# A change to a kernel

A Trainium2 kernel in Tile. Each change is traced through the code before it is run; then its result is given, and at the end why.

## The inputs

From the reference program:

~~~python
D_MODEL = 1024
BATCH = 1
SEQ = 2048
DEPTH = 1
DEC_BATCH = 8
DEC_SEQ = 8
PAST_LEN = 16384
PAGE_SIZE = 128
N_META = 16
CHUNK = 64
DN_HEADS = 4
DN_HEAD_DIM = 128
DN_WIDTH = DN_HEADS * DN_HEAD_DIM
CONV_W = 4
ML_HEADS = 4
ML_HEAD_DIM = 128
ML_WIDTH = ML_HEADS * ML_HEAD_DIM
S5_GROUP = 16
S5_WIDTH = 512
S5_GROUPS = S5_WIDTH // S5_GROUP
S5_STATE = 64
N_BRANCH = 3
EPS = 1e-6
NEG = -1e30
IN_SIZES = (3 * DN_WIDTH, DN_WIDTH, DN_HEADS, DN_HEADS,
            3 * ML_WIDTH, ML_WIDTH, ML_WIDTH, ML_HEADS, ML_HEADS,
            S5_WIDTH, S5_WIDTH, N_BRANCH * D_MODEL)
IN_COLS = 4 * DN_WIDTH + 2 * DN_HEADS + 5 * ML_WIDTH + 2 * ML_HEADS + 2 * S5_WIDTH + N_BRANCH * D_MODEL
kernel_name = 'hybrid_gdn_mlstm_s5_decode_step'
_first_inputs = setup_inputs
_narrow_inputs = setup_inputs
~~~

The reference program's inputs, by name, type and shape:

~~~text
x_prompt: float32 [1, 2048, 1024]
x_sample: float32 [8, 8, 1024]
state_dn_conv: float32 [1, 8, 3, 1536]
state_dn_s: float32 [1, 8, 4, 128, 128]
state_ml_c: float32 [1, 8, 4, 128, 128]
state_ml_n: float32 [1, 8, 4, 128]
state_ml_m: float32 [1, 8, 4]
state_s5_re: float32 [1, 8, 32, 64]
state_s5_im: float32 [1, 8, 32, 64]
meta_tokens: float32 [16, 1024]
norm_w: float32 [1, 1024]
w_in: float32 [1, 1024, 8720]
b_gate: float32 [1, 3072]
dn_conv_w: float32 [1, 4, 1536]
dn_a_log: float32 [1, 4]
dn_dt_bias: float32 [1, 4]
dn_norm_w: float32 [1, 128]
ml_bias_i: float32 [1, 4]
ml_bias_f: float32 [1, 4]
ml_norm_w: float32 [1, 128]
s5_lambda_re: float32 [1, 32, 64]
s5_lambda_im: float32 [1, 32, 64]
s5_log_dt: float32 [1, 32]
s5_b_re: float32 [1, 32, 64, 16]
s5_b_im: float32 [1, 32, 64, 16]
s5_c_re: float32 [1, 32, 16, 64]
s5_c_im: float32 [1, 32, 16, 64]
s5_d: float32 [1, 512]
s5_w_glu: float32 [1, 512, 512]
s5_b_glu: float32 [1, 512]
w_branch_dn: float32 [1, 512, 1024]
w_branch_ml: float32 [1, 512, 1024]
w_branch_s5: float32 [1, 512, 1024]
w_out: float32 [1, 1024, 1024]
final_norm_w: float32 [1024]
~~~

## The kernel

This version passes the check below. Parts that the changes do not touch are left out, as marked.

~~~python
import math
from contextlib import ExitStack
import numpy as np
import concourse.bass as bass
import concourse.tile as tile
from concourse import mybir
F32 = mybir.dt.float32
F32R = mybir.dt.float32r
AF = mybir.ActivationFunctionType
OP = mybir.AluOpType
AX = mybir.AxisListType
PSUM = bass.MemoryType.PSUM
# ... lines 13 to 19 left out
NTOK = N0 + 2048
P = 128
BLOCKS = (2, 3, 3, 3, 3, 2)
# ... lines 23 to 28 stand in the diff
    "z": (256, 4), "uc": (NTMAX * P, 2), "s5u": (TMAX, 2), "s5i": (TMAX, 2), "s5w": (512, 4),
}
GROUP = {
    "rX": "rows", "rE": "rows", "rD": "rows", "rW": "rows", "rC": "rows", "rM": "rows", "rH": "rows",
    "nacc": "acc", "nsq": "wide", "cacc": "wide", "zt": "wide", "zo": "wide", "fin": "wide", "mt": "wide",
    "macc": "wide", "ox": "wide", "s5g": "wide", "raw": "raw", "junk": "junk",
    "dneg": "ta", "mlew": "ta", "dndd": "tb", "mldd": "tb", "kd": "tc", "kw": "tc", "x": "td", "va": "td",
# ... lines 36 to 42 stand in the diff
V_NW, V_TAP, V_BG, V_DNN, V_MLN, V_S5D, V_BGLU, V_FN, V_RB, V_AL, V_LDT, V_LR, V_LI, NV = (
    0, 8, 56, 80, 81, 82, 86, 90, 98, 99, 100, 116, 132, 148)
C_ID, C_M, C_M0, C_SGN, C_AL, C_GA, C_DE, C_A, C_B, C_HM, C_RST, C_SEQ, NCON = (
# ... lines 46 to 73 left out
class Kernel:
    def __init__(self, ctx, tc, I, O):
        self.ctx, self.tc, self.nc, self.I, self.O = ctx, tc, tc.nc, I, O
        nc = tc.nc
        self.V, self.A, self.G, self.E = nc.vector, nc.scalar, nc.gpsimd, nc.tensor
# ... lines 79 to 82 left out
        self.wp = pool("weights", 2)
        self.tp = pool("temps", 2)
        self.sp = pool("small", 2)
# ... lines 86 to 91 stand in the diff
    def const(self, shape, dt=F32, name="c"):
        n = self.name(name)
        return self.cp.tile(list(shape), dt, name=n, tag=n)
    def unit(self, shape, dt=F32, name="u"):
        assert int(np.prod(shape[1:])) <= UNIT, shape
        t = self.gp.tile([P, UNIT], dt, name=self.name(name), tag="unit")
        n = int(np.prod(shape[1:]))
        v = t[:, 0:n]
        if len(shape) == 3:
            v = v.rearrange("p (a b) -> p a b", a=shape[1])
        elif len(shape) == 4:
            v = v.rearrange("p (a b c) -> p a b c", a=shape[1], b=shape[2])
        return v
    def temp(self, shape, tag, dt=F32):
        group = GROUP[tag]
        size, bufs = POOL[group]
        n = int(np.prod(shape[1:]))
        assert n <= size, (tag, shape)
        t = self.tp.tile([P, size], dt, name=self.name(tag), tag=group, bufs=bufs)
        v = t[:shape[0], 0:n]
        if len(shape) == 3:
            v = v.rearrange("p (a b) -> p a b", a=shape[1])
        elif len(shape) == 4:
            v = v.rearrange("p (a b c) -> p a b c", a=shape[1], b=shape[2])
        elif len(shape) == 5:
            v = v.rearrange("p (a b c d) -> p a b c d", a=shape[1], b=shape[2], c=shape[3])
        return v
    def small(self, shape, tag, dt=F32, bufs=2):
        return self.sp.tile(list(shape), dt, name=self.name(tag), tag=tag, bufs=bufs)
    def ps(self, shape):
        t = self.pr.tile([P, 512], F32, name=self.name("pr"), tag="pr")
        n = int(np.prod(shape[1:]))
        v = t[:shape[0], 0:n]
        if len(shape) == 3:
            v = v.rearrange("p (a b) -> p a b", a=shape[1])
        elif len(shape) == 4:
            v = v.rearrange("p (a b c) -> p a b c", a=shape[1], b=shape[2])
        return v
    def copy(self, eng, out, in_):
        if eng is self.A:
            return self.A.copy(out, in_)
        return eng.tensor_copy(out, in_)
    def act(self, out, in_, f, **k):
        return self.A.activation(out, in_, f, **k)
    def tt(self, eng, out, a, b, op):
        return eng.tensor_tensor(out, a, b, op=op)
    def ts(self, eng, out, a, s1, op0, s2=None, op1=None):
        if op1 is None:
            return eng.tensor_scalar(out, a, s1, None, op0=op0)
        return eng.tensor_scalar(out, a, s1, s2, op0=op0, op1=op1)
    def stt(self, out, a, s, b, op0, op1):
        return self.V.scalar_tensor_tensor(out, a, s, b, op0=op0, op1=op1)
    def mm(self, out, lhsT, rhs, start=True, stop=True, **k):
        return self.E.matmul(out, lhsT, rhs, start=start, stop=stop, **k)
# ... lines 146 to 157 left out
        if also_sqrt is not None:
            self.tt(self.V, also_sqrt, out, x, OP.mult)
    def weights(self, src, k0):
# ... lines 161 to 169 stand in the diff
        o = t[:, :T]
        for k in range(nk):
            if k % 4 == 0:
                h, l = self.weights(src, k)
            self.mm(o, h[:, k % 4], xh(k), start=k == 0, stop=False)
            self.mm(o, h[:, k % 4], xl(k), start=False, stop=False)
            self.mm(o, l[:, k % 4], xh(k), start=False, stop=k == nk - 1)
        return o
    def proj(self, cb):
        return self.product(self.I["wi"][cb], 8, lambda k: self.xh[k // 4][:, k % 4, :],
                            lambda k: self.xl[k // 4][:, k % 4, :], self.T)
    def setup(self):
        nc, I = self.nc, self.I
# ... lines 183 to 206 left out
        self.cbuf = [self.const([P, 12, 3]) for _ in range(2)]
        self.S = [self.const([P, NH, P]) for _ in range(2)]
        self.C = [self.const([P, NH, 129]) for _ in range(2)]
        self.mcar = [self.const([64, 1]) for _ in range(2)]
# ... lines 211 to 216 left out
    def block(self, b):
        self.b = b
        n0 = sum(BLOCKS[:b])
        self.tiles = []
        off = 0
        if b == 0:
            self.tiles.append((0, N0))
            off = N0
        for _ in range(BLOCKS[b]):
            self.tiles.append((off, P))
            off += P
        self.T = off
        self.nt = len(self.tiles)
        self.t0 = 0 if b == 0 else N0 + n0 * P
        self.first = b == 0
        self.last = b == len(BLOCKS) - 1
        self.p0 = N0 if self.first else 0
        self.segs = ([(0, 8, 8), (NS, 1, NM)] if self.first else []) + [(self.p0, BLOCKS[b], P)]
    def norm(self):
        T, V = self.T, self.V
        xt, acc = [], self.temp([P, TMAX], "nacc")
        xu = [self.unit([P, 4, T], name="xt") for _ in range(2)]
        for k in range(8):
            x = xu[k // 4][:, k % 4]
            self.nc.sync.dma_start(x, self.I["xt"][k, :, self.t0:self.t0 + T])
            sq = self.temp([P, TMAX], "nsq")
            if k == 0:
                self.act(acc[:, :T], x, AF.Square)
            else:
                self.act(sq[:, :T], x, AF.Square)
                self.tt(V, acc[:, :T], acc[:, :T], sq[:, :T], OP.add)
            xt.append(x)
        rb = self.rstd_row(acc)
        self.xh = [self.xp.tile([P, 4, TMAX], F32R, name=self.name("xh"), tag="xh", bufs=2)[:, :, :T] for _ in range(2)]
        self.xl = [self.xp.tile([P, 4, TMAX], F32R, name=self.name("xl"), tag="xl", bufs=2)[:, :, :T] for _ in range(2)]
        for k in range(8):
            self.stt(xt[k], xt[k], self.vec[:, V_NW + k:V_NW + k + 1], rb, OP.mult, OP.mult)
            self.A.copy(self.xh[k // 4][:, k % 4], xt[k])
            self.tt(V, self.xl[k // 4][:, k % 4], xt[k], self.xh[k // 4][:, k % 4], OP.subtract)
    def rstd_row(self, acc):
        T, V, nt = self.T, self.V, self.nt
        pc = self.ps([P, nt])
        for i, (o, n) in enumerate(self.tiles):
            self.mm(pc[:, i:i + 1], acc[:, o:o + P], self.ones[:, 0:1])
# ... lines 261 to 265 left out
        for i, (o, n) in enumerate(self.tiles):
            self.ts(V, dg[:, o:o + n], self.ident[:, :n], r[:, i:i + 1], OP.mult)
        rb = self.ps([P, T])
        self.mm(rb, self.ones, dg[:, :T])
        return rb
    def bc(self, src, c0, ns, L, p0, p1, at):
        v = src[p0:p1, c0:c0 + ns * L].rearrange("p (s l) -> p s l", s=ns)
        return v[:, :, at:at + 1].to_broadcast([p1 - p0, ns, L])
    def sv(self, t, c0, ns, L, p0, p1):
        return t[p0:p1, c0:c0 + ns * L].rearrange("p (s l) -> p s l", s=ns)
    def rows(self):
        T, V, A, b = self.T, self.V, self.A, self.b
        ps = self.product(self.I["ws"], 8, lambda k: self.xh[k // 4][:, k % 4, :],
                          lambda k: self.xl[k // 4][:, k % 4, :], T)
        R = lambda tag: self.temp([P, TMAX + 1], tag)
        X = R("rX")
        con = self.con
        self.act(X[:, :T], ps, AF.Identity, bias=self.rbias, scale=con[:, C_SGN:C_SGN + 1])
        e, d, w, acc = R("rE"), R("rD"), R("rW"), R("rC")
        u = X[0:64, :T]
# ... lines 286 to 301 left out
        for c0, ns, L in self.segs:
            if L == P:
                for s in range(ns):
                    c = c0 + s * P
# ... lines 306 to 309 left out
        self.copy(V, IG[32:64, :T], X[64:96, :T])
        M = R("rM")
# ... lines 312 to 334 left out
        if self.last:
# ... lines 336 to 338 left out
        self.tt(V, RS[32:64, :T], CS[32:64, :T], Mt[32:64], OP.subtract)
        for c0, ns, L in self.segs:
            o = self.sv(RS, c0, ns, L, 64, 96)
            i = self.sv(RS, c0, ns, L, 32, 64)
            if L == 8:
                self.tt(V, o, i, self.minit[32:64, :, None].to_broadcast([32, 8, 8]), OP.add)
            elif L == NM:
                self.ts(V, o, i, BIG, OP.add)
            else:
                self.tt(V, o, i, self.bc(M, c0, ns, L, 32, 64, 0), OP.add)
        igb = IG
        self.tt(V, igb[32:64, :T], IG[32:64, :T], CS[32:64, :T], OP.subtract)
        self.ts(V, X[0:32, :T], CS[0:32, :T], con[0:32, C_AL:C_AL + 1], OP.mult)
        self.ts(V, X[32:64, :T], igb[32:64, :T], con[32:64, C_AL:C_AL + 1], OP.mult)
        for c0, ns, L in self.segs:
            for p, src in ((0, CS), (32, RS)):
                o = self.sv(X, c0, ns, L, p, p + 32)
                self.stt(o, self.bc(src, c0, ns, L, p, p + 32, L - 1), con[p:p + 32, C_GA:C_GA + 1], o, OP.mult, OP.add)
        self.stt(X[32:64, :T], Mt[32:64], con[32:64, C_DE:C_DE + 1], X[32:64, :T], OP.mult, OP.add)
        nt = self.nt
        pc = self.ps([P, nt, P])
        for i, (o, n) in enumerate(self.tiles):
            self.tr(pc[:n, i, :], X[:, o:o + n])
        col = self.small([P, NTMAX, P], "col")
        self.col = col
        for i, (o, n) in enumerate(self.tiles):
            if n < P:
                self.G.memset(col[:, i], 0.0)
                self.A.copy(col[:n, i], pc[:n, i])
        f = 1 if self.first else 0
        self.A.copy(col[:, f:nt], pc[:, f:nt])
# ... lines 370 to 380 left out
        self.A.copy(hi, RS[0:96, :T])
        self.tt(V, lo, RS[0:96, :T], hi, OP.subtract)
        self.ts(V, lo, lo, con[0:96, C_B:C_B + 1], OP.mult)
        self.stt(lo, hi, con[0:96, C_A:C_A + 1], lo, OP.mult, OP.add)
        self.rx = self.unit([P, nt, 512], F32R, name="rx")
        for i, (o, n) in enumerate(self.tiles):
            v = self.rx[0:96, i, 0:4 * n].rearrange("p (h n) -> p h n", h=4)
            self.tt(V, v, LG[0:96, None, o:o + n].to_broadcast([96, 4, n]),
                    con[0:96, C_HM:C_HM + 4][:, :, None].to_broadcast([96, 4, n]), OP.mult)
    def spread(self, i, g):
        n = self.tiles[i][1]
        p = self.ps([P, 4 * n])
        self.mm(p, self.onesr[32 * g:32 * g + 32], self.rx[32 * g:32 * g + 32, i, 0:4 * n])
        return p.rearrange("p (h n) -> p h n", h=4)
    def dn_proj(self, n):
        T, b, p0 = self.T, self.b, self.p0
        ps = self.proj(CB_DN + n)
        raw = self.temp([P, TMAX + 32], "raw")
# ... lines 399 to 402 left out
        if self.first:
# ... lines 404 to 406 left out
            self.A.copy(rs[:, :, 3:11], ps[:, 0:NS].rearrange("p (s l) -> p s l", s=8))
            self.copy(self.G, self.scst[:, n], rs[:, :, 8:11])
            self.G.memset(raw[:, so:so + 3], 0.0)
            parts.append((acc[:, 0:NS].rearrange("p (s l) -> p s l", s=8), lambda j: rs[:, :, j:j + 8]))
# ... lines 411 to 413 left out
        self.A.copy(raw[:, so + 3:so + 3 + T - p1], ps[:, p1:T])
        parts.append((acc[:, p1:T], lambda j: raw[:, so + j:so + j + T - p1]))
        self.copy(self.G, self.cbuf[(b + 1) % 2][:, n], raw[:, so + T - p1:so + T - p1 + 3])
        self.act(acc[:, :T], ps, AF.Copy, scale=tap(3))
        for o, src in parts:
            for j in range(3):
                self.stt(o, src(j), tap(j), o, OP.mult, OP.add)
# ... lines 421 to 424 left out
    def dn_proj_all(self):
        self.dn = [self.unit([P, 4, self.T], name="dn") for _ in range(3)]
# ... lines 427 to 430 left out
        if self.last:
            self.nc.scalar.dma_start(self.O["p_conv"], self.cbuf[(self.b + 1) % 2])
    def dn_pre(self):
        V, A, nt = self.V, self.A, self.nt
# ... lines 435 to 439 left out
        for i, (o, n) in enumerate(self.tiles):
            for j, src in enumerate((q, k)):
                t = self.ps([n, 4, P])
                junk = self.temp([P, P], "junk")
                for h in range(4):
                    self.tr(t[:, h], src[:, h, o:o + n])
# ... lines 446 to 455 left out
        self.Pm = self.unit([P, nt, 4, P], name="P")
        self.At = self.unit([P, nt, 4, P], name="At")
        self.egl = []
        if self.first:
            self.G.memset(self.Pm[:, 0], 0.0)
        scr = self.scr_p
        for i, (o, n) in enumerate(self.tiles):
# ... lines 463 to 467 left out
            for h in range(4):
                self.stt(dd[:, h], g[:n, h], self.col[:n, i, h:h + 1], m[:n, :n], OP.subtract, OP.min)
            self.act(dd, dd, AF.Exp)
            qk = self.ps([n, 4, n])
            for h in range(4):
                self.mm(qk[:, h], k[:, h, o:o + n], q[:, h, o:o + n])
            kk = self.ps([n, 4, n])
            for h in range(4):
                self.mm(kk[:, h], k[:, h, o:o + n], k[:, h, o:o + n])
            self.tt(V, self.At[:n, i, :, :n], qk, dd, OP.mult)
            self.tt(self.G, dd, dd, self.a[:n, i, :, None].to_broadcast([n, 4, n]), OP.mult)
# ... lines 479 to 485 stand in the diff
                self.copy(V, e, eg[:, :, 7:NS:8])
            else:
                e = self.small([P, 4, 1], "egl", bufs=NTMAX + 2)
                self.copy(V, e, eg[:, :, n - 1:n])
            self.egl.append(e)
    def dn_inv(self):
        V, G, nt = self.V, self.G, self.nt
        n = 16 * nt
        Bm = self.unit([P, 32, 32], name="invP")
# ... lines 495 to 501 stand in the diff
            w = 32 - i
            t = tmp[:n, :i * w].rearrange("p (a b) -> p a b", a=i)
# ... lines 504 to 514 stand in the diff
        n = self.tiles[i][1]
        U = self.temp([P, 4, P], "U")
        G.memset(U, 0.0)
        sl = lambda bl: slice(bl * 32, bl * 32 + 32)
        hs = slice(4 * i, 4 * i + 4)
        for bl in range(4):
            self.copy(G, U[sl(bl), :, sl(bl)], self.UC[sl(bl), hs])
        if n < P:
            return U
        Pm = self.Pm[:, i]
# ... lines 525 to 527 left out
        for a in (0, 2):
            for h in range(4):
                self.mm(z[sl(a + 1), h], Pm[sl(a), h, sl(a + 1)], self.QC[sl(a), 4 * i + h], tile_position=(32 * a, 32 * a + 32))
# ... lines 531 to 533 left out
        for a in (0, 2):
            for h in range(4):
                self.mm(u[sl(a), h], Z[sl(a + 1), h, 0:32], self.UC[sl(a + 1), 4 * i + h], tile_position=(32 * a + 32, 32 * a))
        for h in range(4):
            self.mm(u[sl(1), h], self.UC[sl(1), 4 * i + h], Z[sl(1), h, 0:32], tile_position=(32, 32))
        for a in (0, 2):
            self.copy(A, U[sl(a), :, sl(a + 1)], u[sl(a)])
        G.memset(Q[0:32, :, 32:64], 0.0)
        self.copy(G, Q[0:32, :, 0:32], self.QC[sl(0), hs])
        self.copy(G, Q[32:64, :, 32:64], self.QC[sl(1), hs])
        self.copy(A, Q[32:64, :, 0:32], u[sl(1)])
        z2 = self.ps([P, 4, 64])
        for h in range(4):
            self.mm(z2[64:128, h], Pm[0:64, h, 64:128], Q[:, h, :], tile_position=(0, 64))
# ... lines 548 to 550 left out
        for h in range(4):
            self.mm(u2[0:64, h], Z2[64:128, h], U[64:128, h, 64:128], tile_position=(64, 0))
        self.copy(A, U[0:64, :, 64:128], u2[0:64])
        return U
    def tok(self, src, o, n):
        t = self.ps([n, 4, P])
        for h in range(4):
            self.tr(t[:, h], src[:, h, o:o + n])
        return t
    def b4(self, t, i, n):
        return t[:n, i, :, None].to_broadcast([n, 4, P])
    def dn_tile(self, i):
        V, A, G = self.V, self.A, self.G
        o, n = self.tiles[i]
        q, k, v = self.dn
        U = self.dn_merge(i)
# ... lines 567 to 574 left out
        else:
            ks = self.ps([n, 4, P])
            for h in range(4):
                self.mm(ks[:, h], k[:, h, o:o + n], S[:, h])
            for h in range(4):
                self.stt(x[:, h], ks[:, h], self.eg[:, i, h:h + 1], x[:, h], OP.mult, OP.add)
            self.tt(G, Sn, S, self.egl[i].to_broadcast([P, 4, P]), OP.mult)
        ut = self.ps([n, 4, P])
        for h in range(4):
            self.mm(ut[:, h], U[:n, h, :n], x[:n, h])
        self.tt(V, vw[:n], ut, self.b4(self.a, i, n), OP.mult)
        ot = self.ps([n, 4, P])
        if n < P:
            for h in range(4):
                self.mm(ot[:, h], self.At[:n, i, h, :n], vw[:n, h], start=True, stop=False, skip_group_check=True)
                self.mm(ot[:NS, h], qs[:, h], self.ident, start=False, stop=True, skip_group_check=True)
            self.dn_samples_out(kd, vw)
            su = self.ps([P, 4, P])
            for h in range(4):
                self.mm(su[:, h], kd[NS:n, h], vw[NS:n, h])
            self.A.copy(S, su)
        else:
            for h in range(4):
                self.mm(ot[:, h], q[:, h, o:o + n], S[:, h], start=True, stop=False)
                self.mm(ot[:, h], self.At[:, i, h], vw[:, h], start=False, stop=True)
            su = self.ps([P, 4, P])
            for h in range(4):
                self.mm(su[:, h], kd[:, h], vw[:, h])
            self.tt(V, Sn, Sn, su, OP.add)
            self.s_i = 1 - self.s_i
        self.store_raw(self.Pm, self.oss, i, ot, n)
    def store_raw(self, unit, ss, i, ot, n):
        self.A.copy(unit[:n, i], ot)
        junk = self.temp([P, P], "junk")
        for h in range(4):
            self.act(junk[:n], unit[:n, i, h], AF.Square, accum_out=ss[:n, i, h:h + 1])
    def dn_samples_in(self, x):
# ... lines 612 to 617 left out
        for h in range(4):
            for g in range(2):
                st = self.temp([P, 4, P], "st")
                self.nc.sync.dma_start(st, self.I["dns"][h, :, 4 * g:4 * g + 4])
                for s in range(4 * g, 4 * g + 4):
                    self.mm(pp[:, h, 16 * s:16 * s + 16], st[:, s - 4 * g], kq[:, h, s].rearrange("p a b -> p (a b)"))
# ... lines 624 to 626 left out
        for h in range(4):
            self.A.copy(ks[:, h].rearrange("p (s l) -> p s l", s=8), pv[:, h, :, 0])
            self.A.copy(qs[:, h].rearrange("p (s l) -> p s l", s=8), pv[:, h, :, 1])
# ... lines 630 to 635 left out
    def samples_update(self, h, states, out, left, right, decay):
        for g in range(2):
            q = slice(4 * g, 4 * g + 4)
# ... lines 639 to 641 left out
            sq = self.con[:NS, C_SEQ + 4 * g:C_SEQ + 4 * g + 4][:, :, None].to_broadcast([NS, 4, P])
            self.tt(self.V, e[:NS], right[:NS, h:h + 1, 0:P].to_broadcast([NS, 4, P]), sq, OP.mult)
            self.tt(self.G, st, st, decay[:, h, q, None].to_broadcast([P, 4, P]), OP.mult)
            su = self.ps([P, 4, P])
            self.mm(su, left[:NS, h], e[:NS])
# ... lines 647 to 659 left out
    def finish(self, raw, f, gate, scale, name):
        T = self.T
        for i, (o, n) in enumerate(self.tiles):
# ... lines 663 to 676 left out
        ps = self.proj(cb)
        t = self.temp([P, TMAX], "zt")[:, :self.T]
        self.act(t, ps, AF.Tanh, scale=0.5)
        self.stt(t, t, 1.0, ps, OP.add, OP.mult)
        return t
    def ml_proj_all(self):
        T = self.T
        self.ml = [self.unit([P, 4, T], name="ml") for _ in range(3)]
# ... lines 685 to 688 left out
    def ml_tile(self, i):
        V, A, G = self.V, self.A, self.G
# ... lines 691 to 702 left out
        for h in range(4):
            self.mm(qk[:, h], k[:, h, o:o + n], q[:, h, o:o + n])
# ... lines 705 to 709 left out
        A.copy(va[:n, :, 0:P], self.tok(v, o, n))
# ... lines 711 to 714 left out
        else:
            self.tt(G, Cn, C, ew[:, :, n - 1:n].to_broadcast([P, 4, 129]), OP.mult)
        for a in range(2):
            num = self.ps([n, 2, 129])
            for j in range(2):
                h = 2 * a + j
                if n < P:
                    self.mm(num[:, j], dd[:, h], va[:n, h], start=True, stop=False, skip_group_check=True)
                    self.mm(num[:NS, j, 0:P], nu[0][:, h], self.ident, start=False, stop=False, skip_group_check=True)
                    self.mm(num[:NS, j, P:P + 1], nu[1][:, h], self.ones[:, 0:1], start=False, stop=True, skip_group_check=True)
                else:
                    self.mm(num[:, j], q[:, h, o:o + n], C[:, h], start=True, stop=False)
                    self.mm(num[:, j], dd[:, h], va[:, h], start=False, stop=True)
            hs = slice(2 * a, 2 * a + 2)
            A.copy(self.mraw[:n, i, hs], num[:, :, 0:P])
            self.copy(V, self.mden[:n, i, hs], num[:, :, P])
# ... lines 731 to 735 left out
        for a in range(2):
            su = self.ps([P, 2, 129])
            for j in range(2):
                h = 2 * a + j
                r = slice(NS, n) if n < P else slice(0, n)
                self.mm(su[:, j], kw[r, h], va[r, h])
            hs = slice(2 * a, 2 * a + 2)
            if n < P:
                self.copy(V, C[:, hs], su)
            else:
                self.tt(V, Cn[:, hs], Cn[:, hs], su, OP.add)
        if n == P:
            self.c_i = 1 - self.c_i
    def ml_samples_in(self, ew):
        q = self.ml[0]
        pp = self.ps([P, 4, NS])
        for h in range(4):
            for g in range(2):
                st = self.temp([P, 4, P], "st")
                self.nc.sync.dma_start(st, self.I["mlc"][h, :, 4 * g:4 * g + 4])
                for s in range(4 * g, 4 * g + 4):
                    self.mm(pp[:, h, 8 * s:8 * s + 8], st[:, s - 4 * g], q[:, h, 8 * s:8 * s + 8])
        nu = self.temp([P, 4, NS], "Z")
        self.A.copy(nu, pp)
        qn = self.temp([P, 4, NS], "Z")
        for h in range(4):
            self.tt(self.V, qn[:, h].rearrange("p (s l) -> p s l", s=8), q[:, h, 0:NS].rearrange("p (s l) -> p s l", s=8),
                    self.mln[:, h, :, None].to_broadcast([P, 8, 8]), OP.mult)
        return nu, qn
    def ml_samples_out(self, ew, kw, va):
# ... lines 766 to 768 left out
        for h in range(4):
            self.samples_update(h, self.I["mlc"], self.O["s_mlc"], kw, va, cr)
            self.mm(pn[:, h], kw[:NS, h], self.con[:NS, C_SEQ:C_SEQ + 8])
# ... lines 772 to 777 left out
        ps = self.proj(CB_MLO + h)
        t = self.temp([P, TMAX], "zo")[:, :self.T]
        self.act(t, ps, AF.Tanh, scale=0.5)
        self.stt(t, t, 1.0, z, OP.add, OP.mult)
        return t
    def s5_setup(self):
        V, A, G, nc = self.V, self.A, self.G, self.nc
        sm = lambda s: self.const([P, 16], name=s)
        ldt, lr, li = (self.vec[:, c:c + 16] for c in (V_LDT, V_LR, V_LI))
        tt, ts = (lambda *a: self.tt(V, *a)), (lambda *a: self.ts(V, *a))
# ... lines 788 to 807 left out
        def cmul(o, a, b, shape):
            x, y, t2, t3 = (self.temp(shape, "s5m%d" % j) if len(shape) == 3 else self.small(shape, "s5c%d" % j, bufs=1)
# ... lines 810 to 812 left out
            tt(t2, a[0], b[1], OP.mult)
            tt(t3, a[1], b[0], OP.mult)
            tt(o[0], x, y, OP.subtract)
            tt(o[1], t2, t3, OP.add)
# ... lines 817 to 824 left out
        cmul(c2(4), c2(2), c2(2), [P, 16])
        self.s5A = c2(4)
        p1 = self.small([P, 2, 16], "s5p1", bufs=1)
        p2 = self.small([P, 2, 16], "s5p2", bufs=1)
        cmul((p1[:, 0], p1[:, 1]), (co, si), (co, si), [P, 16])
        cmul((p2[:, 0], p2[:, 1]), (p1[:, 0], p1[:, 1]), (p1[:, 0], p1[:, 1]), [P, 16])
        cf = self.small([P, 2, 16], "s5cf", bufs=1)
        am = self.small([P, 16], "s5am", bufs=1)
        nl = self.small([P, 16], "s5nl", bufs=1)
        ts(am, pw[:, 1, 0], -1.0, OP.add)
        ts(nl, li, -1.0, OP.mult)
# ... lines 836 to 846 left out
        bc = lambda t: t[:, :, None].to_broadcast([P, 16, 16])
        Bb = self.temp([P, 2, 16, 16], "s5Bb")
        cmul((Bb[:, 0], Bb[:, 1]), (bc(cf[:, 0]), bc(cf[:, 1])), (B[:, 0], B[:, 1]), [P, 16, 16])
        Y = [self.unit([P, 16, 64], name="s5Y") for _ in range(2)]
        CA = [self.unit([P, 16, 80], name="s5CA") for _ in range(2)]
        for j in range(4):
            s = slice(16 * j, 16 * j + 16)
            cmul((Y[0][:, :, s], Y[1][:, :, s]), (bc(pw[:, 3 - j, 0]), bc(pw[:, 3 - j, 1])), (Bb[:, 0], Bb[:, 1]), [P, 16, 16])
        for j in range(5):
            s = slice(16 * j, 16 * j + 16)
            cmul((CA[0][:, :, s], CA[1][:, :, s]), (bc(pw[:, j, 0]), bc(pw[:, j, 1])), (Ct[:, 0], Ct[:, 1]), [P, 16, 16])
        self.ts(V, CA[1], CA[1], -1.0, OP.mult)
# ... lines 859 to 865 stand in the diff
                for g in range(2):
                    s = slice(64 * g, 64 * g + 64)
                    self.copy(G, xb[s, :, 16 * g:16 * g + 16], Y[j][s, ps4, 48:64])
                Xb.append(xb)
                x = self.temp([P, 4, P], "s5X%d" % j)
# ... lines 871 to 877 stand in the diff
                    self.tr(p[:, a], x[:, a])
# ... lines 879 to 903 stand in the diff
            for j in range(2):
                self.copy(V, tb[j][:, :, 1:2], p2[:, j, ps4][:, :, None])
            m = 1
            while m < L:
                w = min(m, L - m)
                last = [tb[j][:, :, m:m + 1].to_broadcast([P, 4, w]) for j in range(2)]
                src = [tb[j][:, :, 1:1 + w] for j in range(2)]
                dst = [tb[j][:, :, m + 1:m + 1 + w] for j in range(2)]
                x, y = (self.temp([P, 4, 64], "s5m%d" % j)[:, :, :w] for j in range(2))
                for o, (a, bb), op in ((dst[0], (0, 1), OP.subtract), (dst[1], (1, 0), OP.add)):
                    tt(x, src[0], last[a], OP.mult)
                    tt(y, src[1], last[bb], OP.mult)
                    tt(o, x, y, op)
                m *= 2
            for j in range(2):
                nc.scalar.dma_start(self.s5p[f, j], tb[j].rearrange("p a b -> p (a b)"))
        self.s5car = [self.const([P, 2, 16], name="s5car") for _ in range(2)]
        V.memset(self.s5car[0], 0.0)
        self.s5h0 = self.const([P, 2, 16, 8], name="s5h0")
        nc.scalar.dma_start(self.s5h0, self.I["s5h"])
        self.s5ho = self.const([P, 2, 16, 8], name="s5ho")
    def s5_proj(self):
        n = self.T // 4
        self.s5n = n
        self.us = self.us_d[self.b % 2]
        self.ys = self.ys_d[self.b % 2]
        for f in range(4):
# ... lines 931 to 939 stand in the diff
        c0 = NS // 4 if self.first else 0
        m = n - c0
# ... lines 942 to 956 stand in the diff
            self.mm(br[:, a], W[1][:, a], U[:, a])
        for a in range(4):
            self.mm(bi[:, a], W[2][:, a], U[:, a])
        cs, sn = (t[:, :, 1:1 + m] for t in tb)
        N1 = TMAX // 4 + 1
        assert c0 + m + 1 <= N1
        t1, t2, t3, t4, t5, t6 = (self.temp([P, 4, N1], "s5a%d" % j) for j in range(1, 7))
        M = lambda t: t[:, :, 0:m]
        self.tt(V, M(t1), br[:, :, c0:], cs, OP.mult)
        self.tt(V, M(t3), bi[:, :, c0:], sn, OP.mult)
        self.tt(G, M(t1), M(t1), M(t3), OP.add)
        self.tt(V, M(t2), bi[:, :, c0:], cs, OP.mult)
        self.tt(V, M(t4), br[:, :, c0:], sn, OP.mult)
        self.tt(G, M(t2), M(t2), M(t4), OP.subtract)
        xr, xi, gr, gi = t1, t2, t5, t6
        car, carn = self.s5car[self.b % 2], self.s5car[(self.b + 1) % 2]
        for j, (g, x) in enumerate(((gr, xr), (gi, xi))):
            self.copy(V, g[:, :, 0:1], car[:, j, ps4][:, :, None])
            for a in range(4):
                V.tensor_tensor_scan(g[:, a, 1:1 + m], self.s5R[:, 4 * f + a:4 * f + a + 1].to_broadcast([P, m]), x[:, a, 0:m],
                                     g[:, a, 0:1], OP.mult, OP.add)
        hr, hi = t1, t2
        c1, s1 = (t[:, :, 0:m + 1] for t in tb)
        M = lambda t: t[:, :, 0:m + 1]
        off = c0
        hv0 = [t[:, :, off:off + m + 1] for t in (t1, t2)]
        self.tt(G, hv0[0], M(gr), c1, OP.mult)
        self.tt(G, M(t3), M(gi), s1, OP.mult)
        self.tt(V, hv0[1], M(gr), s1, OP.mult)
        self.tt(V, M(t4), M(gi), c1, OP.mult)
        self.tt(G, hv0[0], hv0[0], M(t3), OP.subtract)
        self.tt(V, hv0[1], hv0[1], M(t4), OP.add)
        hs = (hr, hi)
        for j in range(2):
            self.copy(V, carn[:, j, ps4][:, :, None], hs[j][:, :, off + m:off + m + 1])
        if self.first:
            hv = [t[:, :, 0:16].rearrange("p a (s l) -> p a s l", l=2) for t in hs]
            bv = [t[:, :, 0:16].rearrange("p a (s l) -> p a s l", l=2) for t in (br, bi)]
            Ar, Ai = (t[:, ps4][:, :, None].to_broadcast([P, 4, 8]) for t in self.s5A)
            x, y = (self.small([P, 4, 8], "s5s%d" % j, bufs=1) for j in range(2))
            for j in range(2):
                self.copy(V, hv[j][:, :, :, 0], self.s5h0[:, j, ps4])
            for l in range(2):
                hp = [hv[j][:, :, :, l] for j in range(2)]
                out = [hv[j][:, :, :, 1] for j in range(2)] if l == 0 else [self.s5ho[:, j, ps4] for j in range(2)]
                for j, (u, w, op) in enumerate(((Ar, Ai, OP.subtract), (Ai, Ar, OP.add))):
# ... lines 1003 to 1007 left out
        for a in range(4):
            self.mm(yp[:, a], W[0][:, a], U[:, a], start=True, stop=False)
            self.mm(yp[:, a], W[3][:, a], hr[:, a, 0:n], start=False, stop=False)
# ... lines 1011 to 1017 stand in the diff
            nc.scalar.dma_start(self.O["s_s5"], self.s5ho)
    def s5_finish(self):
        V, A, G, n, T = self.V, self.A, self.G, self.s5n, self.T
        y = self.unit([P, 4, T], name="y5")
        yh = self.unit([P, 4, T], F32R, name="yh")
        yl = self.unit([P, 4, T], F32R, name="yl")
# ... lines 1024 to 1033 stand in the diff
            self.act(t, yf, AF.Square)
            self.ts(V, t, t, 0.044715, OP.mult, 1.0, OP.add)
            self.tt(G, t, t, yf, OP.mult)
            self.act(t, t, AF.Tanh, scale=math.sqrt(2 / math.pi))
            self.stt(yf, t, 1.0, yf, OP.add, OP.mult)
            A.copy(yh[:, f], yf)
            self.tt(V, yl[:, f], yf, yh[:, f], OP.subtract)
        oh = self.unit([P, 4, T], F32R, name="s5h")
        ol = self.unit([P, 4, T], F32R, name="s5l")
        for f in range(4):
# ... lines 1044 to 1051 left out
            A.copy(oh[:, f], o)
            self.tt(V, ol[:, f], o, oh[:, f], OP.subtract)
        return oh, ol
    def mix(self, br):
        V, A, G, T = self.V, self.A, self.G, self.T
        self.mh = [self.unit([P, 4, T], F32R, name="mh") for _ in range(2)]
# ... lines 1058 to 1071 stand in the diff
                    self.tt(G, acc, acc, t, OP.add)
            A.copy(self.mh[d // 4][:, d % 4], acc)
            self.tt(V, self.ml_[d // 4][:, d % 4], acc, self.mh[d // 4][:, d % 4], OP.subtract)
    def out(self):
        V, A, G, T = self.V, self.A, self.G, self.T
        hu = [self.unit([P, 4, T], name="h") for _ in range(2)]
# ... lines 1078 to 1095 left out
    def run(self):
        tc = self.tc
        self.s5_len = max(n * P // 4 + (NM // 4 if i == 0 else 0) for i, n in enumerate(BLOCKS))
        self.scr = []
        dt = lambda shape, s: tc.dram_tile(list(shape), F32, name=s)
# ... lines 1101 to 1123 stand in the diff
                for t in (self.oss, self.mss, self.mden):
                    self.G.memset(t, 1.0)
            self.mraw = self.unit([P, self.nt, 4, P], name="mraw")
# ... lines 1127 to 1139 left out
            s5 = self.s5_finish()
            x = self.small(sh, "mx")[:, :nt]
            self.ts(self.V, x, self.qss[:, :nt], EPS, OP.add, float(P), OP.mult)
# ... lines 1143 to 1149 stand in the diff
_SHAPES = {
    "yt": (8, P, NTOK), "p_conv": (P, 12, 3), "s_conv": (P, 12, 8, 3), "p_dns": (P, 4, P), "s_dns": (4, P, 8, P),
    "p_mlc": (P, 4, 129), "s_mlc": (4, P, 8, P), "s_mln": (P, 4, 8), "p_m": (4, 1), "s_m": (4, 8),
# ... lines 1153 to 1155 left out
def _layout(i):
# ... lines 1157 to 1163 left out
    for cb in range(CB_GATE):
        k = max(q for q in base if q <= cb)
        cols.append(base[k] + (cb - k) * P)
    for d in range(8):
        for j in range(3):
            cols.append(5648 + j * D + d * P)
# ... lines 1170 to 1186 left out
    for k, n in enumerate(("dn_dt_bias", "ml_bias_f", "ml_bias_i")):
# ... lines 1188 to 1207 left out
    I = {k[3:-5]: nc.dram_tensor(k, a.shape, mybir.dt.from_np(a.dtype), kind="ExternalInput").ap() for k, a in arrays.items()}
# ... lines 1209 to 1237 left out
~~~

## The check

Each version is built for the chip and then run in the instruction-level simulator with its race detector on. The run must end, and the outputs must be finite and agree with the reference within bounds. A version can fail by a data race, a semaphore race, a deadlock, NaN or inf, wrong values, a read of memory that it has not written, or a refusal by the build. The simulator fills memory that was never written with NaN and refuses most reads of bytes that still belong to an earlier tile. Tile gives a tile its slot at its first write; tiles of one tag take their slots in the order in which the code first writes them, while other ready work may be reordered; a deadlock over slots is found when the kernel is built.

## Change 1, to the kernel above

~~~diff
--- before.py
+++ after.py
@@ -23,6 +23,7 @@
 NTMAX = 3
 TMAX = 384
 UNIT = NTMAX * 512
+WPRIO = 400
 POOL = {
     "rows": (516, 7), "wide": (TMAX, 5), "raw": (TMAX + 32, 2), "acc": (TMAX, 1), "junk": (P, 1),
     "ta": (512, 2), "tb": (512, 2), "tc": (512, 2), "td": (516, 3), "te": (512, 2), "u": (512, 2),
@@ -36,7 +37,7 @@
     "vw": "te", "U": "u", "Z": "z", "Q64": "z", "UC": "uc", "QC": "uc", "invT": "z",
     "st": "s5w", "s5u": "s5u", "s5U": "s5i", "s5y": "s5i", "s5w": "s5w", "s5o": "s5w",
     "s5B": "rows", "s5C": "rows", "s5Bb": "rows", "s5X0": "rows", "s5X1": "rows", "s5Xb0": "z", "s5Xb1": "z",
-    "s5Ks": "z", "s5m0": "z", "s5m1": "z", "s5m2": "z", "s5m3": "z", "s5t0": "td", "s5t1": "td",
+    "s5X2": "rows", "s5X3": "rows", "s5m0": "z", "s5m1": "z", "s5m2": "z", "s5m3": "z", "s5t0": "td", "s5t1": "td",
     "s5a1": "rows", "s5a2": "rows", "s5a3": "rows", "s5a4": "rows", "s5a5": "rows", "s5a6": "rows",
 }
 CB_S5U, CB_DN, CB_ML, CB_MLO, CB_MLZ, CB_S5Z, CB_DNZ, CB_GATE = 0, 4, 16, 28, 32, 36, 40, 44
@@ -86,6 +87,7 @@
         self.pd = pool("pdense", 3, space=PSUM)
         self.pr = pool("prec", 5, space=PSUM)
         self.uid = 0
+        self.weng = self.V
     def name(self, s):
         self.uid += 1
         return f"{s}_{self.uid}"
@@ -161,9 +163,10 @@
         w = self.wp.tile([P, 4, P], F32, name=self.name("w"), tag="w", bufs=3)
         h = self.wp.tile([P, 4, P], F32R, name=self.name("wh"), tag="wh", bufs=4)
         l = self.wp.tile([P, 4, P], F32R, name=self.name("wl"), tag="wl", bufs=4)
-        self.nc.sync.dma_start(w, src[:, k0:k0 + 4])
-        self.A.copy(h, w)
-        self.tt(self.V, l, w, h, OP.subtract)
+        with self.tc.high_priority(offset=WPRIO):
+            self.nc.sync.dma_start(w, src[:, k0:k0 + 4])
+            self.A.copy(h, w)
+            self.tt(self.weng, l, w, h, OP.subtract)
         return h, l
     def product(self, src, nk, xh, xl, T):
         t = self.pd.tile([P, 512], F32, name=self.name("pd"), tag="pd")
@@ -479,7 +482,7 @@
             self.tt(V, self.Pm[:n, i, :, :n], kk, dd, OP.mult)
             for bl in range(4):
                 s = slice(bl * 32, bl * 32 + 32)
-                self.nc.gpsimd.dma_start(scr[bl, i].rearrange("h j i -> j h i"), self.Pm[s, i, :, s])
+                self.nc.sync.dma_start(scr[bl, i].rearrange("h j i -> j h i"), self.Pm[s, i, :, s])
             self.tt(self.G, q[:, :, o:o + n], q[:, :, o:o + n], eg, OP.mult)
             if n < P:
                 e = self.small([P, 4, 8], "egl0", bufs=1)
@@ -495,7 +498,7 @@
         Bu = self.unit([P, 32, 32], name="invU")
         tmp = self.temp([P, 256], "invT")
         for bl in range(4):
-            self.nc.gpsimd.dma_start(Bm[bl * 4 * nt:(bl + 1) * 4 * nt], self.scr_p[bl, :nt].rearrange("t h j i -> (t h) j i"))
+            self.nc.sync.dma_start(Bm[bl * 4 * nt:(bl + 1) * 4 * nt], self.scr_p[bl, :nt].rearrange("t h j i -> (t h) j i"))
         G.memset(Bu[:n], 0.0)
         G.memset(Bu[:n].rearrange("p a b -> p (a b)")[:, 0:1024:33], 1.0)
         for i in range(31, 0, -1):
@@ -504,11 +507,11 @@
             self.tt(V, t, Bm[:n, 0:i, i:i + 1].to_broadcast([n, i, w]), Bu[:n, i:i + 1, i:32].to_broadcast([n, i, w]), OP.mult)
             self.tt(V, Bu[:n, 0:i, i:32], Bu[:n, 0:i, i:32], t, OP.subtract)
         for bl in range(4):
-            self.nc.gpsimd.dma_start(self.scr_u[bl, :nt].rearrange("t h j i -> (t h) j i"), Bu[bl * 4 * nt:(bl + 1) * 4 * nt])
+            self.nc.sync.dma_start(self.scr_u[bl, :nt].rearrange("t h j i -> (t h) j i"), Bu[bl * 4 * nt:(bl + 1) * 4 * nt])
         self.UC = self.temp([P, NTMAX * 4, 32], "UC")
         self.QC = self.temp([P, NTMAX * 4, 32], "QC")
         for bl in range(4):
-            self.nc.gpsimd.dma_start(self.UC[bl * 32:bl * 32 + 32, :4 * nt], self.scr_u[bl, :nt].rearrange("t h j i -> j (t h) i"))
+            self.nc.sync.dma_start(self.UC[bl * 32:bl * 32 + 32, :4 * nt], self.scr_u[bl, :nt].rearrange("t h j i -> j (t h) i"))
         V.transpose(self.QC[:, :4 * nt].rearrange("p a b -> p (a b)"), self.UC[:, :4 * nt].rearrange("p a b -> p (a b)"))
     def dn_merge(self, i):
         V, A, G = self.V, self.A, self.G
@@ -859,7 +862,7 @@
         L = self.s5_len
         for f in range(4):
             ps4 = slice(4 * f, 4 * f + 4)
-            X, Xb = [], []
+            X, Xb, CB = [], [], []
             for j in range(2):
                 xb = self.temp([P, 4, 32], "s5Xb%d" % j)
                 G.memset(xb, 0.0)
@@ -871,7 +874,8 @@
                 G.memset(x, 0.0)
                 for g in range(2):
                     s = slice(64 * g, 64 * g + 64)
-                    self.copy(G, x[s, :, s], Y[j][s, ps4])
+                    for t in range(4):
+                        self.copy(G, x[s, :, 32 * t + 16 * g:32 * t + 16 * g + 16], Y[j][s, ps4, 16 * t:16 * t + 16])
                 X.append(x)
                 p = self.ps([P, 4, P])
                 for a in range(4):
@@ -879,25 +883,27 @@
                 w = self.temp([P, 4, P], "s5o")
                 self.A.copy(w, p)
                 nc.scalar.dma_start(self.s5w[f, 1 + j], w.rearrange("p a b -> p (a b)"))
-                c = self.temp([P, 4, P], "s5o")
-                G.memset(c, 0.0)
-                for g in range(2):
-                    s = slice(64 * g, 64 * g + 64)
-                    self.copy(G, c[s, :, s], CA[j][s, ps4, 16:80])
-                nc.scalar.dma_start(self.s5w[f, 3 + j], c.rearrange("p a b -> p (a b)"))
-            K = self.ps([32, 4, 64])
+                for k0 in (0, 1):
+                    c = self.temp([P, 4, P], "s5o" if k0 else "s5X%d" % (2 + j))
+                    G.memset(c, 0.0)
+                    for g in range(2):
+                        s = slice(64 * g, 64 * g + 64)
+                        for t in range(4):
+                            self.copy(G, c[s, :, 32 * t + 16 * g:32 * t + 16 * g + 16],
+                                      CA[j][s, ps4, 16 * (k0 + t):16 * (k0 + t) + 16])
+                    if k0:
+                        nc.sync.dma_start(self.s5w[f, 3 + j], c.rearrange("p a b -> p (a b)"))
+                    else:
+                        CB.append(c)
+            K = self.ps([32, 4, P])
             for a in range(4):
                 for j in range(2):
-                    self.mm(K[:, a], Xb[j][:, a], CA[j][:, 4 * f + a, 0:64], start=j == 0, stop=j == 1)
-            Ks = self.temp([32, 4, 64], "s5Ks")
-            self.copy(V, Ks, K)
+                    self.mm(K[:, a], Xb[j][:, a], CB[j][:, a], start=j == 0, stop=j == 1)
             Tm = self.temp([P, 4, P], "s5o")
             G.memset(Tm, 0.0)
-            for g in range(2):
-                for j in range(4):
-                    r = 64 * g + 16 * j
-                    nc.scalar.dma_start(Tm[r:r + 16, :, r:64 * g + 64], Ks[16 * g:16 * g + 16, :, 0:64 - 16 * j])
-            nc.scalar.dma_start(self.s5w[f, 0], Tm.rearrange("p a b -> p (a b)"))
+            for j in range(4):
+                self.copy(V, Tm[32 * j:32 * j + 32, :, 32 * j:], K[:, :, 0:P - 32 * j])
+            nc.sync.dma_start(self.s5w[f, 0], Tm.rearrange("p a b -> p (a b)"))
             tb = [self.temp([P, 4, L + 1], "s5t%d" % j) for j in range(2)]
             V.memset(tb[0][:, :, 0:1], 1.0)
             V.memset(tb[1][:, :, 0:1], 0.0)
@@ -931,9 +937,11 @@
             ps = self.proj(CB_S5U + f)
             u = self.temp([P, 4, TMAX // 4], "s5u")[:, :, :n]
             self.A.copy(u, ps.rearrange("p (c j) -> p j c", j=4))
-            for g in range(8):
-                d = self.us[4 * f + g // 2, 64 * (g % 2):64 * (g % 2) + 64, 0:n].rearrange("(j h) c -> h j c", j=4)
-                self.nc.gpsimd.dma_start(d, u[16 * g:16 * g + 16])
+            self.nc.sync.dma_start(self.feat(self.us, f), u)
+    def feat(self, d, f):
+        return d[:, P * f:P * f + P, 0:self.s5n].rearrange("j f c -> f j c")
+    def pairs(self, d, f, j):
+        return d[j, P * f:P * f + P, 0:self.s5n].rearrange("(a q) c -> q a c", q=32)
     def s5_scan(self, f):
         V, A, G, nc, n = self.V, self.A, self.G, self.nc, self.s5n
         c0 = self.p0 // 4 if self.first else 0
@@ -942,15 +950,16 @@
         L1 = self.s5_len + 1
         ps4 = slice(4 * f, 4 * f + 4)
         U = self.temp([P, 4, TMAX // 4], "s5U")[:, :, :n]
-        nc.gpsimd.dma_start(U, self.us[ps4, :, 0:n].rearrange("a p c -> p a c"))
+        for j in range(4):
+            nc.sync.dma_start(U[32 * j:32 * j + 32], self.pairs(self.us, f, j))
         W = {}
         for j in (1, 2, 0, 3, 4):
             W[j] = self.temp([P, 4, P], "s5w")
-            nc.gpsimd.dma_start(W[j].rearrange("p a b -> p (a b)"), self.s5w[f, j])
+            nc.sync.dma_start(W[j].rearrange("p a b -> p (a b)"), self.s5w[f, j])
         tb = []
         for j in range(2):
             t = self.temp([P, 4, L1], "s5t%d" % j)
-            nc.gpsimd.dma_start(t.rearrange("p a b -> p (a b)"), self.s5p[f, j])
+            nc.sync.dma_start(t.rearrange("p a b -> p (a b)"), self.s5p[f, j])
             tb.append(t)
         br, bi = self.ps([P, 4, n]), self.ps([P, 4, n])
         for a in range(4):
@@ -1011,7 +1020,8 @@
             self.mm(yp[:, a], W[4][:, a], hi[:, a, 0:n], start=False, stop=True)
         Yt = self.temp([P, 4, TMAX // 4], "s5y")[:, :, :n]
         A.copy(Yt, yp)
-        nc.gpsimd.dma_start(self.ys[ps4, :, 0:n].rearrange("a p c -> p a c"), Yt)
+        for j in range(4):
+            nc.sync.dma_start(self.pairs(self.ys, f, j), Yt[32 * j:32 * j + 32])
         if f == 3 and self.last:
             nc.scalar.dma_start(self.O["p_s5"], carn)
         if f == 3 and self.first:
@@ -1024,10 +1034,8 @@
         for f in range(4):
             u = self.temp([P, 4, TMAX // 4], "s5u")[:, :, :n]
             yv = y[:, f].rearrange("p (j c) -> p j c", j=4)
-            for g in range(8):
-                sel = lambda d: d[4 * f + g // 2, 64 * (g % 2):64 * (g % 2) + 64, 0:n].rearrange("(j h) c -> h j c", j=4)
-                self.nc.gpsimd.dma_start(u[16 * g:16 * g + 16], sel(self.us))
-                self.nc.gpsimd.dma_start(yv[16 * g:16 * g + 16], sel(self.ys))
+            self.nc.sync.dma_start(u, self.feat(self.us, f))
+            self.nc.sync.dma_start(yv, self.feat(self.ys, f))
             yf = y[:, f]
             self.stt(yv, u, self.vec[:, V_S5D + f:V_S5D + f + 1], yv, OP.mult, OP.add)
             t = self.temp([P, TMAX], "s5g")[:, :T]
@@ -1058,14 +1066,14 @@
         self.ml_ = [self.unit([P, 4, T], F32R, name="ml") for _ in range(2)]
         for d in range(8):
             acc = self.temp([P, TMAX], "macc")[:, :T]
-            for j in range(3):
+            for j in (1, 2, 0):
                 c = d * 3 + j
                 pg = self.proj(CB_GATE + c)
                 t = self.temp([P, TMAX], "mt")[:, :T]
                 self.act(t, pg, AF.Tanh, scale=0.5, bias=self.halfv[:, V_BG + c:V_BG + c + 1])
                 h, l = br[j]
                 pb = self.product(self.I["wb"][c], 4, lambda k: h[:, k], lambda k: l[:, k], T)
-                if j == 0:
+                if j == 1:
                     self.stt(acc, t, 1.0, pb, OP.add, OP.mult)
                 else:
                     self.stt(t, t, 1.0, pb, OP.add, OP.mult)
@@ -1101,23 +1109,24 @@
         self.s5w = dt([4, 5, P, 512], "s5w")
         self.s5p = dt([4, 2, P, 4 * (self.s5_len + 1)], "s5p")
         nm = TMAX // 4
-        self.us_d = [dt([16, P, nm], "us%d" % i) for i in range(2)]
-        self.ys_d = [dt([16, P, nm], "ys%d" % i) for i in range(2)]
+        self.us_d = [dt([4, 512, nm], "us%d" % i) for i in range(2)]
+        self.ys_d = [dt([4, 512, nm], "ys%d" % i) for i in range(2)]
         scr_p = [dt([4, NTMAX, 4, 32, 32], "scrp%d" % i) for i in range(2)]
         scr_u = [dt([4, NTMAX, 4, 32, 32], "scru%d" % i) for i in range(2)]
         self.setup()
         for b in range(len(BLOCKS)):
             self.block(b)
             self.scr_p, self.scr_u = scr_p[b % 2], scr_u[b % 2]
-            self.norm()
+            if b == 0:
+                self.norm()
             self.rows()
             self.s5_proj()
             self.dn_proj_all()
-            if b == 0:
-                self.s5_setup()
             self.dn_pre()
             self.dn_inv()
             self.ml_proj_all()
+            if b == 0:
+                self.s5_setup()
             sh = [P, NTMAX, 4]
             self.oss, self.mss, self.mden = (self.small(sh, s) for s in ("oss", "mss", "mden"))
             if self.first:
@@ -1143,7 +1152,17 @@
             f = self.factors(self.oss[:, :nt], x)
             dn = self.finish(self.Pm, f, lambda h: self.silu2(CB_DNZ + h), self.halfv[:, V_DNN:V_DNN + 1], "dn")
             self.mix((dn, ml, s5))
+            here = dict(self.__dict__)
+            if not self.last:
+                self.block(b + 1)
+                self.norm()
+                nxt = self.xh, self.xl
+                uid = self.uid
+                self.__dict__.update(here)
+                self.uid = uid
             self.out()
+            if not self.last:
+                self.xh, self.xl = nxt
         nc, O = self.nc, self.O
         nc.scalar.dma_start(O["p_dns"], self.S[self.s_i])
         nc.scalar.dma_start(O["p_mlc"], self.C[self.c_i])
~~~

### Trace

1. Hunks in diff order.
- `WPRIO`; `GROUP` loses `s5Ks` (tag `z`), gains `s5X2`, `s5X3` (tag `rows`).
- `self.weng = self.V`; weight load and split move under `high_priority` (tags `w`, `wh`, `wl`).
- `dn_pre`, `dn_inv`: DMAs over `scr_p`, `scr_u`, `UC` move from the Pool queue to SP.
- `s5_setup`: columns regrouped from 64g+16t to 32t+16g; `K` grows to [32,4,128]; `Tm` filled by Vector copies; stores issued from SP.
- `s5_proj`, `s5_scan`, `s5_finish`: `us`/`ys` become [4,512,96] with `feat` and `pairs`.
- `mix`: branch order 1, 2, 0.
- `run`: `s5_setup` moves from after `dn_proj_all` to after `ml_proj_all`; `norm` of block b+1 runs before `out` of block b.

2. Weights. `w`, `h`, `l` are still written in code order within their tags, with 3, 4 and 4 slots. Each product needs at most two pairs of h and l, and priority moves issue time only; data dependencies stay. `weng` is Vector, as before, on SBUF operands.

3. DMA queue changes. Are these transfers legal on SP? They are plain fp32 copies with no cast, accumulate or transpose mode, and the Trainium skill's DMA page assigns plain transfers to SP or ACT. Same-queue issue order does not order a write against a later read, but the tiles and `dram_tile` buffers are tracked, so Tile supplies the waits. Largest piece: `U[32j:32j+32]`, 32×4 runs, far below 65,535 descriptors per engine.

4. Does the new S5 layout agree end to end? For f=0, feature 16·grp+h goes by `feat` to d[j, feature, c]. `pairs` splits 128 features as (a q), q=32, so a = grp//2 and q = 16(grp%2)+h. U row is 32j+16g+h. X columns: `32 * t + 16 * g` from `Y[..., 16t:16t+16]`; transposed, the rows are 32t+16g+h, matching U. With k0=1, t=0..3 reads CA columns 16..79, as the old `16:80`. With k0=0 it reads 0..63. The layouts agree.

5. `K`: 4×128 fp32 = 512 words, exactly one bank. For each a, j=0 starts and j=1 stops before the next a starts, so a later clear of the bits cannot harm a finished group. CB is zero off its g block, so K's cross-g entries are zero. `Tm` for j=0 copies 128 columns, j=1 copies 96 to rows 32..63 from column 32, j=3 copies 32. Starts are at multiples of 32, Vector reads one PSUM input, and `G.memset(Tm, 0.0)` covers the rest. Row (j), column (t') receives lag t'-j, which is the old triangular block.

6. Tag `rows` has 7 slots. Per f it takes X0, X2, X1, X3, each dead after the transposes or K. Four live tiles fit. `s5o` in `s5w` has 4 slots, each freed by its store.

7. `mix`: j=1 comes first and writes `acc`; 2 and 0 add. The test `if j == 1` matches.

8. `norm` ahead of `out`: `xh`/`xl` have two slots each, last read by the gates in `mix`, so they free. The dictionary is restored with `uid` kept, and `nxt` is put back after `out`. Whether the unprinted part of `out` reads `xh` cannot be seen; the restore leaves old handles there.

9. The moved `s5_setup` and tag `unit`. Which units are live when `Y` and `CA` are first written? `dn` holds 3, and `dn_tile` reads them later (`q, k, v = self.dn`). `Pm` is read in `dn_merge`, `At` in `dn_tile`. `ml` holds 3, read in `ml_tile`. That is 8; `rx` may be a ninth. `Y` takes 2 and `CA` 2 while Y is still needed by the X loops. So at least 12 must coexist. Formerly it ran with `rx`, `dn` 3, Y 2, CA 2: 8.

10. The unit slot count is in left-out lines, so it is bounded by bytes. One unit is 1536×4 = 6144 B. Temps: rows 14448, wide 7680, raw 3328, acc 1536, junk 512, ta/tb/tc 12288, td 6192, te 4096, u 4096, z 4096, uc 3072, s5u 3072, s5i 3072, s5w 8192: 75680. Weights 11×2048 = 22528; xh/xl 4×6144 = 24576. Together 122784. Twelve units add 73728: 196512.

11. The Trainium skill's SBUF page gives about 208 KiB usable, leaving about 16,300. Constants seen: cbuf 288, S 4096, C 4128, s5h0 and s5ho 2048, together 10560; `col` twice 3072; `ident`, `ones`, `onesr` about 1536; `vec` and `halfv` about 1184; `scst` about 1152. That is 17504 before masks, powers and other smalls. Twelve slots thus do not appear to fit; `mix` (6 branch units, 4 outputs) suggests 10 or 11.

12. With 11 or fewer, can a later reader run early and free a slot? Y takes what is left; a `CA` write then waits for a unit freed by `dn_tile` or `ml_tile`. Tile 0 (n<P) needs `st`, tag `s5w`, in `dn_samples_in` and `ml_samples_in`. Tiles of a tag are first written in code order, and the `s5o` tiles of `s5_setup` precede `st` in that tag. Several of them hold CA data or K, so they wait for CA. Full tiles of `dn_tile` need `Z` in tag `z`, also behind `s5m` tiles held by the blocked `cmul`. `mraw` lies behind CA too. The cycle closes: CA waits for dn/ml units, their readers wait for `s5w` and `z`, those wait for CA.

13. Weighing: the layout, banks and DMA orders close. What remains is the slot cycle, which would be met at build on any schedule, subject to the unseen slot count and the approximate byte limit. The forecast is a deadlock over `unit` slots; if the pool holds 12 or 13, the riskiest new access is `U[32j:32j+32]`, closed by the matching `pairs` layout.

Verdict before the run: it deadlocks (chance of passing: 30 in 100).

### Result

The version deadlocked.

~~~text
DeadlockException: Deadlock detected!
Tile s5t1_477_2337 (needed by I-2339, InstMemset from kernel.py::909) is waiting for a slot of tag 'td' of pool 'temps' (bufs=3); all of that tag's slots are held by s5t0_446_2170, s5t0_476_2336, s5t1_447_2171.
Tile U_864_4134 (needed by I-4135, InstMemset from kernel.py::520) is waiting for a slot of tag 'u' of pool 'temps' (bufs=2); all of that tag's slots are held by U_799_3840, U_846_4031.
Tile s5u_889_4264 (needed by I-4265, InstDMACopy from kernel.py::1037) is waiting for a slot of tag 's5u' of pool 'temps' (bufs=2); all of that tag's slots are held by s5u_885_4240, s5u_887_4252.
Tile raw_1484_7092 (needed by I-7094, InstTensorCopy from kernel.py::135) is waiting for a slot of tag 'raw' of pool 'temps' (bufs=2); all of that tag's slots are held by raw_1466_6996, raw_1475_7044.
Tile s5X2_466_2256 (needed by I-2257, InstMemset from kernel.py::888) is waiting for a slot of tag 'rows' of pool 'temps' (bufs=7); all of that tag's slots are held by s5Bb_387_1962, s5C_386_1959, s5X0_433_2072, s5X0_463_2238, s5X1_439_2115, s5X2_436_2090, s5X3_442_2133.
Tile s5Y_393_1974 (needed by I-1986, InstTensorTensor from kernel.py::139) is waiting for a slot of tag 'unit' of pool 'units' (bufs=10); all of that tag's slots are held by At_234_1223, P_233_1222, dn_103_492, dn_104_493, dn_105_494, ml_258_1397, ml_259_1398, ml_260_1399, rx_70_328, s5Y_392_1973.
Tile s5m0_404_1997 (needed by I-2001, InstTensorTensor from kernel.py::139) is waiting for a slot of tag 'z' of pool 'temps' (bufs=4); all of that tag's slots are held by s5m2_398_1979, s5m2_402_1989, s5m3_399_1980, s5m3_403_1990.
Tile pd_771_3704 (needed by I-3711, InstMatmult from kernel.py::147) is waiting for a slot of tag 'pd' of pool 'pdense' (bufs=3); all of that tag's slots are held by pd_745_3576, pd_753_3616, pd_763_3664.
[cut]
~~~

## Trying a fix

Steps 9 and 12 found it. The `unit` line confirms `bufs=10`: `At`, `P`, three `dn`, three `ml`, `rx` and one `s5Y` fill it, so the second `s5Y` waits. Setup must precede `ml_proj_all`; after `dn_inv`, six live units leave four for `Y` and `CA`.

~~~diff
--- before.py
+++ after.py
@@ -1125,7 +1125,7 @@
             self.dn_pre()
             self.dn_inv()
-            self.ml_proj_all()
             if b == 0:
                 self.s5_setup()
+            self.ml_proj_all()
             sh = [P, NTMAX, 4]
             self.oss, self.mss, self.mden = (self.small(sh, s) for s in ("oss", "mss", "mden"))
~~~

Six live units (`rx`, three `dn`, `P`, `At`) plus two `Y` and two `CA` make exactly 10; `invP` and `invU` are dead by then. The `ml` units follow once the setup frees four. Pool bytes do not change. The count has no slack. The early `norm` and the new S5 layout have not been reached by a run; their slot counts and indices close on the printed lines, so passing is likely. Chance of passing: 82 in 100.

The patched version passed the check.

The run confirms that setup between `dn_inv` and `ml_proj_all` fits the ten slots; the patched version was not run on a chip. The patch cures the fault and gives up only the place behind `ml_proj_all`. "The `ml` units follow once the setup frees four" is too strict: there are three `ml` units, and each needs only one free slot. "Setup must precede `ml_proj_all`" is too strict as well: with ten slots, setup needs a place ahead of `s5_scan` where at most six other units are alive. The slot count of the early `norm` does not close on the printed lines alone, since most of `out` is left out; it rests on the run, in which the early `norm` passed together with the rest.

## Why change 1 failed

The rule that decides is the one given with the check: tiles of one tag are first written in code order, so a reader that would free a unit cannot take a temporary slot ahead of a stalled setup's tiles. Before the change the call stood after `dn_proj_all`, ahead of `Pm`, `At` and `ml`, so eight units were the peak during setup.

On a chip. The build stops while the instructions are being ordered, so no program exists and nothing reaches a chip.

The trace in hindsight. The forecast was right. Step 9 decided it, by counting the units alive at the new call site; step 12 closed the cycle through later readers.

Step 12 is false in "a `CA` write then waits" and "CA waits for dn/ml units": with ten slots and nine held, the second `Y` waits first, before any `CA` write.

Step 13's "if the pool holds 12 or 13" is doubtful at 12: with `rx` still held, nine plus two `Y` plus two `CA` need 13.

Steps 10 to 12 guessed the slot count, since the pool lines are left out; the message settles it, and settles that `rx` is the ninth held unit. The `s5w` branch of the cycle is not in the printed part of the message. The byte sums recount correctly.

Step 3 is false in "Largest piece": the `feat` transfers have 128×4 runs and the `UC` load up to 32×12, both more than the 32×4 of `U[32j:32j+32]`, though all are far below the limit. Step 1's "stores issued from SP" is too wide: the stores to `self.s5w[f, 1 + j]` and `self.s5p[f, j]` stay on `nc.scalar`. Neither bears on the fault.

To carry over. When a change moves a setup call that takes slots from a shared tag, count the tiles alive at the new place against `bufs`, and check whether the readers that would free them need tags in which that same setup comes first.
